# A change to a kernel

A Trainium2 kernel in raw Bass. Each change is traced through the code before it is run; then its result is given, and at the end why.

## The inputs

From the reference program:

~~~python
D_MODEL = 1024
BATCH = 1
SEQ = 512
DEPTH = 1
DEC_BATCH = 1
DEC_SEQ = 64
PAST_LEN = 256
CHUNK = 64
D_CONV = D_MODEL
CONV_A_WIDTH = 3
N_HEADS = 8
HEAD_K = 128
HEAD_V = 128
KEY_DIM = N_HEADS * HEAD_K
VAL_DIM = N_HEADS * HEAD_V
QKV_DIM = 2 * KEY_DIM + VAL_DIM
CONV_B_WIDTH = 4
D_FF = 4 * D_MODEL
N_ADA = 6
EPS = 1e-6
IN_SPLITS = (D_CONV, D_CONV, D_CONV, KEY_DIM, KEY_DIM, VAL_DIM, VAL_DIM, N_HEADS, N_HEADS, D_MODEL, D_MODEL)
D_IN = sum(IN_SPLITS)
kernel_name = 'hybrid_shortconv_gdn_stream_step'
_drawn_inputs = setup_inputs
def setup_inputs(seed: int = 0) -> dict:
    key = jax.random.key(seed)
    ks = jax.random.split(key, 32)
    nrm = lambda k, shape, s: jax.random.normal(k, shape, jnp.float32) * s
    L = DEPTH
    dt = jnp.exp(jax.random.uniform(ks[20], (L, N_HEADS), jnp.float32, np.log(1e-3), np.log(1e-1)))
    return {
        'x_prompt': nrm(ks[0], (BATCH, SEQ, D_MODEL), 1.0),
        'x_sample': nrm(ks[1], (DEC_BATCH, DEC_SEQ, D_MODEL), 1.0),
        'cache_conv_a': nrm(ks[2], (L, DEC_BATCH, CONV_A_WIDTH - 1, D_CONV), 1.0),
        'cache_conv_qkv': nrm(ks[3], (L, DEC_BATCH, CONV_B_WIDTH - 1, QKV_DIM), 1.0),
        'state_delta': nrm(ks[4], (L, DEC_BATCH, N_HEADS, HEAD_K, HEAD_V), 0.1),
        'c_prompt': nrm(ks[5], (BATCH, D_MODEL), 1.0),
        'c_sample': nrm(ks[6], (DEC_BATCH, D_MODEL), 1.0),
        'ada_w': nrm(ks[7], (L, D_MODEL, N_ADA * D_MODEL), D_MODEL ** -0.5),
        'ada_b': nrm(ks[8], (L, N_ADA * D_MODEL), 0.02),
        'norm1_g': 1.0 + nrm(ks[9], (L, D_MODEL), 0.02),
        'norm2_g': 1.0 + nrm(ks[10], (L, D_MODEL), 0.02),
        'w_in': nrm(ks[11], (L, D_MODEL, D_IN), D_MODEL ** -0.5),
        'conv_a_w': nrm(ks[12], (L, CONV_A_WIDTH, D_CONV), CONV_A_WIDTH ** -0.5),
        'conv_qkv_w': nrm(ks[13], (L, CONV_B_WIDTH, QKV_DIM), CONV_B_WIDTH ** -0.5),
        'a_log': jnp.log(jax.random.uniform(ks[14], (L, N_HEADS), jnp.float32, 1.0, 16.0)),
        'dt_bias': dt + jnp.log(-jnp.expm1(-dt)),
        'out_norm_g': 1.0 + nrm(ks[15], (L, HEAD_V), 0.02),
        'w_a_out': nrm(ks[16], (L, D_CONV, D_MODEL), D_CONV ** -0.5),
        'w_b_out': nrm(ks[17], (L, VAL_DIM, D_MODEL), VAL_DIM ** -0.5),
        'w_o': nrm(ks[18], (L, D_MODEL, D_MODEL), D_MODEL ** -0.5),
        'w_ff1': nrm(ks[19], (L, D_MODEL, D_FF), D_MODEL ** -0.5),
        'w_ff2': nrm(ks[21], (L, D_FF, D_MODEL), D_FF ** -0.5),
        'final_ada_w': nrm(ks[22], (D_MODEL, 2 * D_MODEL), D_MODEL ** -0.5),
        'final_ada_b': nrm(ks[23], (2 * D_MODEL,), 0.02),
        'final_norm_g': 1.0 + nrm(ks[24], (D_MODEL,), 0.02),
    }
def setup_inputs(seed=0):
    import zlib
    import numpy as np
    out = dict(_drawn_inputs(seed))
    spreads = {}
    factors = {'norm2_g': 4.569,
     'out_norm_g': 22.59,
     'final_norm_g': 28.458,
     'final_ada_b': 3.03,
     'cache_conv_a': 5.16}
    for name, (base, spread) in spreads.items():
        noise = np.random.default_rng([zlib.crc32(name.encode()), seed]).standard_normal(out[name].shape)
        drawn = base * np.exp(spread * noise) if base else spread * noise
        out[name] = __import__('jax').numpy.asarray(drawn.astype(out[name].dtype))
    for name, factor in factors.items():
        out[name] = (out[name] * factor).astype(out[name].dtype)
    return out
~~~

## The kernel

This version passes the check below. Parts that the changes do not touch are left out, as marked.

~~~python
import concourse.bass as bass
from concourse import mybir
from concourse.bass import ds
F32 = mybir.dt.float32
F32R = mybir.dt.float32r
ALU = mybir.AluOpType
ACT = mybir.ActivationFunctionType
P = 128
D = 1024
KT = D // P
TP, TS = 512, 64
T = TP + TS
HALF = T // 2
CH = 64
NCH = T // CH
H = 8
HP = H // 2
WA, WB = 3, 4
LEVELS = 6
NEXP = LEVELS - 1
EPS = 1e-6
NQKV = 24
# ... lines 23 to 37 left out
class Chain:
    def __init__(self, eng, sem):
        self.eng, self.sem, self.n, self.base = eng, sem, 0, 0
    def link(self, ins):
        ins.then_inc(self.sem, 1)
        self.n += 1
        self.wait()
    def wait(self):
        self.eng.wait_ge(self.sem, self.base + self.n)
    def note(self, ins):
        ins.then_inc(self.sem, 1)
        self.n += 1
    def loop(self, i, per):
        self.base, self.start, self.per = self.base + self.n + i * per, self.base + self.n, per
# ... lines 52 to 57 left out
def build(nc, t_in, t_out):
# ... lines 59 to 70 left out
        at = cur[0]
# ... lines 72 to 84 left out
    by_chunk = sb("by_chunk", [P, NQKV // 2, NCH, 2, CH], at=r_q)
    Qc, Kc, Vc = by_chunk[:, 0:HP], by_chunk[:, HP:2 * HP], by_chunk[:, 2 * HP:3 * HP]
# ... lines 87 to 95 left out
    ident = sb("ident", [P, P])
# ... lines 97 to 125 left out
    sq = sb("sq", [P, 4, T], at=r_u)
    sq_rows = sb("sq_rows", [P, T], at=r_u + 4 * T * 4)
    nb = sb("nb", [P, 2, 2, HP, CH], at=r_ds)
    vn = sb("vn", [P, HP, P], at=r_ds)
    o_tok = sb("o_tok", [P, HP, P], at=r_ds)
    mm = sb("mm", [P, 2, 2, HP, CH], at=r_ds + 4096)
    qd = sb("qd", [P, H, CH], at=r_ds + 8192)
    dec = sb("dec", [P, 2, HP, CH], at=r_ds + 10240)
    at_ = sb("at", [P, 2, HP, CH], at=r_ds + 12288)
    kbe = sb("kbe", [P, H, CH], at=r_ds + 12288)
    qkt = sb("qkt", [P, 2, HP, CH], at=r_ds + 14336)
# ... lines 137 to 140 left out
    vb = sb("vb", [P, HP, P], at=r_ds + 24576)
    nss, nln, nrm, cq = (sb(f"stat{i}", [P, NCH, HP], at=r_ds + 26624 + 160 * i) for i in range(4))
    st = sb("st", [P, H, P], at=r_ds + 27648)
# ... lines 144 to 149 left out
    og = [sb("og_0", [P, T], at=r_rows), sb("og_1", [P, T], at=r_ds + 29184)]
# ... lines 151 to 164 left out
    dp = nc.alloc_psum_tensor("dp", [P, 4, 512], F32)
    B0, B1, B2, B3 = (dp[:, i, :] for i in range(4))
    x_spill = nc.dram_tensor("x_spill", [P, KT, T], F32, kind="Internal").ap()
    shift_row = nc.dram_tensor("shift_row", [2, D], F32, kind="Internal").ap()
    gate_e = nc.dram_tensor("gate_e", [1, NCH, H, CH], F32, kind="Internal").ap()
    gate_g = nc.dram_tensor("gate_g", [2, NCH, HP, CH], F32, kind="Internal").ap()
    S = {}
# ... lines 172 to 193 left out
    GROUPS = [(2 * g, 2) for g in range(KT // 2)] + [(KT, 1)]
# ... lines 195 to 201 left out
    def wt(w, col, row=0):
# ... lines 203 to 214 left out
    def _(sp):
# ... lines 216 to 218 left out
        def load(n, group, j, src):
# ... lines 220 to 223 left out
            sp.dma_start(w_raw[:, j, :, :], src).then_inc(raw_full[j], 16)
        def row(name, src):
            at, n = VEC[name]
            sp.dma_start(vrows[at % P:at % P + n, at // P, :], src).then_inc(S["rows_in"], 16)
# ... lines 228 to 258 left out
        def decays(g):
# ... lines 260 to 262 left out
            for e in range(2):
                src = gate_g[e:e + 1, c0:c0 + n].rearrange("o c m i -> o (c m i)").to_broadcast([CH, n * HP * CH])
                sp.dma_start(dec[64 * e:64 * e + 64, 0:n].rearrange("p c m i -> p (c m i)"), src)\
                    .then_inc(S["decs_in"], 16)
        def grown(g):
            c0, n = GROUPS[g]
            sp.wait_ge(S["s_done"], c0 + 1)
            src = gate_e[:, c0:c0 + n].rearrange("o c h i -> o (c h i)").to_broadcast([P, n * H * CH])
            sp.dma_start(eg[:, 0:n].rearrange("p c h i -> p (c h i)"), src).then_inc(S["egs_in"], 16)
# ... lines 272 to 315 left out
    def _(pool):
        ch = Chain(pool, S["pool_own"])
# ... lines 318 to 326 left out
        ch.link(pool.affine_select(out=ident[:, :], in_=ident[:, :], compare_op=ALU.not_equal, fill=1.0, base=0,
                                   pattern=[[-1, P]], channel_multiplier=1))
# ... lines 329 to 338 left out
        pool.memset(o_ss[:, 0:1], 0.0).then_inc(S["acc_free"], 2)
# ... lines 340 to 372 left out
        def conv_edge(i, b):
            n = 2 * i + b
            pool.wait_ge(S["acc_free"], n + 1)
# ... lines 376 to 397 left out
        def blocks(g, levels):
            n = GROUPS[g][1]
            for l in levels:
# ... lines 401 to 404 left out
                elif l > 2:
                    pool.wait_ge(S["p1_ready"], g * NEXP + l - 2)
# ... lines 407 to 409 left out
        def zero(g, l):
            n = GROUPS[g][1]
            if l > 1:
                pool.wait_ge(S["x_ready"], g * NEXP + l - 1)
            elif g:
                pool.wait_ge(S["o_rstd"], GROUPS[g][0])
            pool.memset(cols(p1[:, 0:n].rearrange("p c h i -> p (c h i)"), l, 1), 0.0).then_inc(S["p1_zero"], 1)
        pool.wait_ge(S["conv_done"], NQKV)
        pool.wait_ge(S["acc_free"], NQKV + 2)
# ... lines 419 to 432 left out
        pool.wait_ge(S["s_done"], KT + 1)
        pool.dma_start(t_out["s_p"][0, 0].rearrange("h k v -> k h v"), st[:, :, :]).then_inc(S["s_out"], 16)
# ... lines 435 to 437 left out
        pool.dma_start(st[:, :, :], A["state_delta"][0, 0].rearrange("h k v -> k h v")).then_inc(S["s_in"], 16)
# ... lines 439 to 442 left out
        pool.wait_ge(S["s_done"], NCH + 1)
        pool.dma_start(t_out["s_s"][0, 0].rearrange("h k v -> k h v"), st[:, :, :]).then_inc(S["s_out"], 16)
# ... lines 445 to 467 left out
        for e in range(2):
            pool.dma_start(shift[:, e, :], shift_row[e:e + 1, :].to_broadcast([P, D])).then_inc(S["shift_in"], 16)
# ... lines 470 to 484 left out
    def _(pe):
        T_ = nc.tensor
# ... lines 487 to 552 left out
        T_.transpose(B2[:, 0:2 * KT], vrows[0:2 * KT, 0, :], ident[0:2 * KT, 0:2 * KT]).then_inc(S["c_t"], 1)
# ... lines 554 to 588 left out
        def gate_rows(k):
            for ap in (a_hi, a_lo):
                for h, bank in enumerate((B1, B2)):
                    last = T_.matmul(bank[:, 0:HALF], ab_both[:, k, :], ap[:, k, h * HALF:(h + 1) * HALF],
# ... lines 593 to 619 left out
        def square_rows(q):
# ... lines 621 to 624 left out
            for bank, c in ((B0, slice(0, TP)), (B1, slice(TP, T))):
                for j in range(4):
                    last = T_.matmul(bank[32 * j:32 * j + 4, 0:c.stop - c.start], one_of[:, 3 - q:7 - q], sq[:, j, c],
                                     start=(q == 0), stop=(q == 3))
            last.then_inc(S["ss_ready"], 1)
        def token_squares():
            pe.wait_ge(S["ss_rows"], 1)
            for c in range(NCH):
                for p in range(2):
                    sel = ident[:, :].rearrange("p (b e r) -> p e r b", b=2, e=2)[:, p, 0:4, :]
                    last = T_.matmul(B1[64 * p:64 * p + 64, 2 * P + 8 * c:2 * P + 8 * c + 8].rearrange("p (r b) -> p r b", b=2),
                                     sq_rows[:, c * CH:(c + 1) * CH], sel, start=True, stop=True)
            last.then_inc(S["ss_tok"], 1)
        def token_rows():
            pe.wait_ge(S["row_a"], 3)
            pe.wait_ge(S["pool_ready"], 1)
            for c in range(NCH):
                for p in range(2):
                    sel = ident[:, :].rearrange("p (q r) -> p q r", q=4)[:, 0:3, p:H:2]
                    last = T_.matmul(B2[64 * p:64 * p + 64, 12 * c:12 * c + 12].rearrange("p (q h) -> p q h", q=3),
                                     rows[:, c * CH:(c + 1) * CH], sel, start=True, stop=True)
            last.then_inc(S["tok_t"], 1)
        for n in range(4, NQKV):
            products(n, n % 2, a_hi, a_lo)
            if n % 4 == 2 and n < NQKV - 2:
                square_rows((n - 6) // 4)
            elif n == NQKV - 4:
                token_rows()
            elif n == NQKV - 3:
                token_squares()
        pe.wait_ge(S["tok_done"], 1)
        half = [slice(0, 64), slice(64, 128)]
        heads = [(p, hp, 2 * hp + p, half[p], half[1 - p]) for hp in range(HP) for p in range(2)]
        def o_turn(c):
            pe.wait_ge(S["o_normed"], c + 1)
            for hp in range(HP):
                last = T_.transpose(B0[:, hp * P:(hp + 1) * P], o_tok[:, hp, :], ident[:, :])
            last.then_inc(S["o_turned"], 1)
        def group_scores(g):
            c0, n = GROUPS[g]
            pe.wait_ge(S["acc_free"], 2 * KT + 2)
            pe.wait_ge(S["s_done"], c0 + 1)
            if c0:
                o_turn(c0 - 1)
            for e in range(n):
                for p, hp, h, b, o in heads:
                    last = T_.matmul((B2, B3)[e][b, hp * P:(hp + 1) * P], Kc[:, hp, c0 + e, p, :],
                                     by_chunk[:, hp:2 * HP:HP, c0 + e, p, :], start=True, stop=True)
            last.then_inc(S["kkqk_ready"], 1)
        def group_heads(g):
            return [(e, 4 * e + hp, p, hp, b, o) for e in range(GROUPS[g][1]) for p, hp, h, b, o in heads]
        def first_inverse(g):
            pe.wait_ge(S["mt_done"], g + 1)
            for e, at, p, hp, b, o in group_heads(g):
                T_.matmul(B2[b, at * CH:(at + 1) * CH], mm[b, 0, e, hp, :], id64[b, :], start=True, stop=True)
                last = T_.matmul(B3[o, at * CH:(at + 1) * CH], id64[b, :], mm[b, 0, e, hp, :], start=True, stop=True)
            last.then_inc(S["m0_ready"], 1)
            if g == 0:
                pe.wait_ge(S["nln_done"], 1)
                for p in range(2):
                    last = T_.matmul(B1[half[1 - p], P:P + NCH * HP], id64[half[p], :],
                                     nln[half[p], :, :].rearrange("p c h -> p (c h)"), start=True, stop=True)
                last.then_inc(S["nrm_ready"], 1)
        def step_p(g, l):
# ... lines 689 to 691 left out
            else:
                pe.wait_ge(S["m_done"], g * NEXP + l - 1)
            for e, at, p, hp, b, o in group_heads(g):
                last = T_.matmul(cols(B3[o, at * CH:(at + 1) * CH], l, 0), nb[b, l % 2, e, hp, :],
                                 cols(mm[b, 0, e, hp, :], l, 0), start=True, stop=True)
            last.then_inc(S["p1_ready"], 1)
        def step_x(g, l):
            pe.wait_ge(S["p1_done"], g * NEXP + l)
            pe.wait_ge(S["p1_zero"], g * NEXP + l)
            for e, at, p, hp, b, o in group_heads(g):
                if l < NEXP:
                    T_.matmul(cols(B2[b, at * CH:(at + 1) * CH], l, 0), mm[o, 1, e, hp, :], cols(p1[o, e, hp, :], l, 0),
                              start=True, stop=True)
                last = T_.matmul(cols(B3[o, at * CH:(at + 1) * CH], l, 1), p1[o, e, hp, :], cols(mm[o, 1, e, hp, :], l, 1),
                                 start=True, stop=True)
            last.then_inc(S["x_ready"], 1)
        def token_products(g, e):
            c = GROUPS[g][0] + e
            pe.wait_ge(S["acc_free"], NQKV + 2)
            pe.wait_ge(S["m_done"], (g + 1) * NEXP)
            pe.wait_ge(S["s_done"], c + 1)
            for hp in range(HP):
                last = T_.transpose(B3[:, hp * P:(hp + 1) * P], Vc[:, hp, c, :, :].rearrange("p e i -> p (e i)"), ident[:, :])
            last.then_inc(S["tr_ready"], 1)
            pe.wait_ge(S["qd_done"], c + 1)
            pe.wait_ge(S["o_normed"], c)
            if c == 0:
                pe.wait_ge(S["row_v"], 4)
            if c == KT:
                pe.wait_ge(S["s_in"], 16)
            for p, hp, h, b, o in heads:
                T_.matmul(B1[b, hp * P:(hp + 1) * P], qd[:, h, :], st[:, h, :], start=(hp == 0), stop=False,
                          skip_group_check=True)
            pe.wait_ge(S["kbe_done"], c + 1)
            pe.wait_ge(S["o_free"], GROUPS[g][0] + 1)
            for p, hp, h, b, o in heads:
                last = T_.matmul(B0[o, hp * P:(hp + 1) * P], kbe[:, h, :], st[:, h, :], start=True, stop=True)
            last.then_inc(S["ks_ready"], 1)
            for hp in range(HP):
                last = T_.transpose(B2[:, hp * P:(hp + 1) * P], Kc[:, hp, c, :, :].rearrange("p e i -> p (e i)"), ident[:, :])
            last.then_inc(S["kt_ready"], 1)
        def v_product(g, e):
            c = GROUPS[g][0] + e
            pe.wait_ge(S["rhs_done"], c + 1)
            if e == 1:
                o_turn(c - 1)
            for p, hp, h, b, o in heads:
                last = T_.matmul(B3[b, hp * P:(hp + 1) * P], mm[o, 1, e, hp, :], vb[o, hp, :], start=True, stop=True)
            last.then_inc(S["vn_ready"], 1)
        def o_product(g, e):
            c = GROUPS[g][0] + e
            pe.wait_ge(S["vn_done"], c + 1)
            for p, hp, h, b, o in heads:
                last = T_.matmul(B1[b, hp * P:(hp + 1) * P], qkt[b, e, hp, :], vn[b, hp, :], start=False,
                                 stop=(hp == HP - 1), skip_group_check=True)
            last.then_inc(S["o_ready"], 1)
            pe.wait_ge(S["kdt_done"], c + 1)
            for p, hp, h, b, o in heads:
                bank = (B2, B3)[p]
                last = T_.matmul(bank[:, hp * P:(hp + 1) * P], kdt[b, hp, :], vn[b, hp, :], start=True, stop=True)
            last.then_inc(S["ds_ready"], 1)
        PAIR = ((2, group_scores, ()), (8, first_inverse, ()),
                (10, step_p, (1,)), (12, step_x, (1,)), (16, step_p, (2,)), (18, step_x, (2,)),
                (22, step_p, (3,)), (24, step_x, (3,)), (28, step_p, (4,)), (30, step_x, (4,)),
                (34, step_p, (5,)), (36, step_x, (5,)), (39, token_products, (0,)), (42, v_product, (0,)),
                (44, o_product, (0,)), (52, token_products, (1,)), (55, v_product, (1,)), (57, o_product, (1,)))
        SINGLE = ((1, group_scores, ()), (5, first_inverse, ()),
                  (6, step_p, (1,)), (7, step_x, (1,)), (9, step_p, (2,)), (10, step_x, (2,)),
                  (12, step_p, (3,)), (13, step_x, (3,)), (15, step_p, (4,)), (16, step_x, (4,)),
                  (18, step_p, (5,)), (19, step_x, (5,)), (21, token_products, (0,)), (23, v_product, (0,)),
                  (25, o_product, (0,)))
        def mixed(g, n0, tiles, steps):
            k = 0
            for at, step, args in steps + ((tiles * KT, None, ()),):
                while k < at:
                    products(n0 + k // KT, k // KT % 2, a_hi, a_lo, k0=k % KT, k1=k % KT + 1)
                    k += 1
                if step:
                    step(g, *args)
        for g in range(KT // 2):
            late = (4, 2, 0, 0)[g]
            mixed(g, N_MIX + 8 * g, 8, tuple((at + late, step, args) for at, step, args in PAIR))
        mixed(KT // 2, N_TAIL, 4, SINGLE)
        o_turn(KT)
        def ada_reduce(r):
            pe.wait_ge(S["ada_row_sb"], 2 * r + 1)
            pe.wait_ge(S["ada_added"], 4 * KT * r)
            for g in range(2):
                for j in range(4):
                    last = T_.matmul(B2[32 * j:32 * j + 2, :], one_of[:, 3 - g:5 - g], ada_sum[:, g, 512 * j:512 * j + 512],
                                     start=(g == 0), stop=(g == 1))
            last.then_inc(S["ada_used"], KT)
        def ada_late(k):
# ... lines 785 to 792 left out
            for j in range(4):
                last = T_.matmul(B2[32 * j:32 * j + 2, :], c_act[:, k, :], w[:, 512 * j:512 * j + 512],
                                 start=(k == 0), stop=(k == KT - 1))
            last.then_inc(S["ada_used"], 1)
        for n in range(N_TAIL + 4, N_WA):
# ... lines 798 to 800 left out
            elif n == N_WA - 2:
                ada_columns(B3, mrow_l, 4)
        def total(m):
            pe.wait_ge(S["added"], (m + 1) * (KT - 2))
            for b in range(2):
# ... lines 806 to 809 left out
                for h, bank in enumerate((B0, B1)):
                    last = T_.matmul(bank[:, 0:HALF], ones[:, :], acc[:, b, h * HALF:(h + 1) * HALF],
# ... lines 812 to 821 left out
        for n in range(N_WO, N_WO + KT):
            products(n, n % 2, a_hi, a_lo, "y_split", 0)
            if n == N_WO + 1:
                ada_columns(B3, mrow_l, 6)
# ... lines 826 to 832 left out
        for q in range(3):
            group8(N_FF + 8 + 16 * q, a_hi, a_lo)
            if q == 0:
                ada_columns(B3, mrow_l, 8)
            group8(N_FF + 16 + 16 * q, f_hi[q % 2], f_lo[q % 2], "f_split", KT * q)
        def to_tokens(f):
# ... lines 839 to 841 left out
            for t in range(4):
                T_.transpose(dp[:, f % 2, t * P:(t + 1) * P], scaled_x[:, f % 2, t * P:(t + 1) * P], ident[:, :])
            T_.transpose(dp[0:TS, 2 + f % 2, 0:P], scaled_x[:, f % 2, TP:T], ident[:, :]).then_inc(S["z_ready"], 1)
# ... lines 845 to 875 left out
        nt = (WB - 1) * NQKV + (WA - 1) * KT
        pe.wait_ge(S["mod_done"], 3)
        pe.wait_ge(S["tails_done"], 2 + NQKV + KT)
        for g in range(2):
            T_.transpose(dp[0:nt, 2 + g, 0:P], tails[:, g, :], ident[:, :]).then_inc(S["tail_t"], 1)
# ... lines 881 to 898 left out
    def _(act):
        AC = nc.scalar.activation
        ch = Chain(act, S["act_own"])
# ... lines 902 to 904 left out
        def bank(b):
# ... lines 906 to 908 left out
        def row(name, src):
            at, n = VEC[name]
            act.dma_start(vrows[at % P:at % P + n, at // P, :], src).then_inc(S["c_in" if at < 2 * KT else "rows_in"], 16)
# ... lines 912 to 921 left out
        AC(scales[:, 2].rearrange("p k g -> p (k g)"), B2[:, 0:2 * KT], ACT.Exp, scale=-1.0).then_inc(S["cexp_done"], 1)
        act.wait_ge(S["consts"], 2)
        for t in range(5):
            n = P if t < 4 else TS
            act.wait_ge(x_full[t], 16)
            ch.link(AC(sq_out[0:n, :], x_tok[0:n, t, :], ACT.Square, accum_out=ms1[0:n, t:t + 1]))
        ch.wait()
        ch.link(AC(rstd_col, ms1, ACT.Ln, bias=bias[:, 2:3], scale=1.0 / D))
        AC(rstd_col, rstd_col, ACT.Exp, scale=-0.5).then_inc(S["rcol_done"], 1)
# ... lines 931 to 946 left out
        def modulated(k, r, b0, f):
            act.wait_ge(S["t_done"], k * KT + f + 1)
            t = norm_buf[f % 4]
            ch.link(AC(t[:, 0:TP], t[:, 0:TP], ACT.Identity, scale=scales[:, k, f, 0:1], bias=mod[:, r, b0 + f, 0:1]))
# ... lines 951 to 962 left out
        def gates(part):
            if part == 0:
                act.wait_ge(S["ab_ready"], 1)
                AC(ab_e[0:CH, 0:HALF], B1[CH:P, 0:HALF], ACT.Copy)
                AC(ab_e[0:CH, HALF:T], B2[CH:P, 0:HALF], ACT.Copy).then_inc(S["ab_low"], 1)
            elif part == 1:
                act.wait_ge(S["ab_sum"], 1)
                ch.note(AC(ab_sb[0:32, :], ab_sb[0:32, :], ACT.Identity, bias=bias[0:32, 0:1]))
                ch.link(AC(ab_sb[32:CH, :], ab_sb[32:CH, :], ACT.Copy, scale=-1.0))
                ln_exp()
                ch.note(AC(bias[0:H, 4:5], bias[0:H, 1:2], ACT.Exp))
                ch.link(AC(ab_e[0:CH, :], ab_sb[0:CH, :], ACT.Abs))
                ch.link(AC(ab_e[0:CH, :], ab_e[0:CH, :], ACT.Exp, scale=-1.0))
# ... lines 976 to 991 left out
            w_split(n + 2, group + (j + 2) // 4, (j + 2) % 4)
        def qkv_out(n, b, m, side):
            act.wait_ge(S["conv_done"], n + 1)
            AC(by_chunk[:, m, 0:KT, side, :], acc[:, b, 0:TP].rearrange("p (c i) -> p c i", i=CH), ACT.Silu)
            AC(by_chunk[:, m, KT, side, :], acc[:, b, TP + 3:T + 3], ACT.Silu).then_inc(S["acc_free"], 1)
        for n in range(4):
            qkv_in(n, 0, n)
            if n:
                qkv_out(n - 1, (n - 1) % 2, (n - 1) // 2, (n - 1) % 2)
                gates(n - 1)
        def square(t):
            act.wait_ge(S["acc_free"], t + 1 + 2)
            if t >= 4:
                act.wait_ge(S["ss_ready"], t // 4)
            AC(sq[:, t % 4, :].rearrange("p (c i) -> p c i", i=CH), by_chunk[:, t // 2, :, t % 2, :], ACT.Square)\
                .then_inc(S["sq_ready"], 1)
        for n in range(4, NQKV):
            qkv_in(n, n // 4, n % 4)
            qkv_out(n - 1, (n - 1) % 2, (n - 1) // 2, (n - 1) % 2 if n <= 2 * KT else n % 2)
            for t in ((0, 1, 2) if n == 4 else (n - 2,)):
                if t < 2 * KT:
                    square(t)
            if n == NQKV - 5:
                act.wait_ge(S["ss_ready"], 4)
                AC(sq_rows[:, 0:TP], B0, ACT.Copy)
                AC(sq_rows[:, TP:T], B1[:, 0:TS], ACT.Copy).then_inc(S["ss_rows"], 1)
        qkv_out(NQKV - 1, 1, NQKV // 2 - 1, 0)
        def free(n, group, j):
            w_split(n + 2, group + (j + 2) // 4, (j + 2) % 4)
        def evac(n, b, out, func=ACT.Copy, scale=1.0, also=None, value=0):
# ... lines 1022 to 1024 left out
            AC(halves(out), bank(b), func, scale=scale).then_inc(S["bank_free"], 1)
        def decay(g):
            n = GROUPS[g][1]
            act.wait_ge(S["dd_done"], g + 1)
            AC(dec[:, 0:n], dec[:, 0:n], ACT.Exp).then_inc(S["dec_done"], 1)
        def step_copy(g, l):
            n = GROUPS[g][1]
            act.wait_ge(S["p1_ready"], g * NEXP + l)
            AC(cols(p1[:, 0:n].rearrange("p c h i -> p (c h i)"), l, 0), cols(B3[:, 0:n * HP * CH], l, 0), ACT.Copy)\
                .then_inc(S["p1_done"], 1)
        def out_norm(c):
            act.wait_ge(S["o_ready"], c + 1)
            for hp in range(HP):
                ch.note(AC(o_sq[:, hp, :], B1[:, hp * P:(hp + 1) * P], ACT.Square, accum_out=o_ss[:, hp:hp + 1]))
            ch.wait()
            for hp in range(HP):
                ch.note(AC(o_ss[:, HP + hp:HP + hp + 1], o_ss[:, hp:hp + 1], ACT.Ln, bias=cq[:, c, hp:hp + 1],
# ... lines 1042 to 1044 left out
        def out_turned(c):
            act.wait_ge(S["o_turned"], c + 1)
            AC(Qc[:, :, c], B0.rearrange("p (h e i) -> p h e i", h=HP, e=2), ACT.Copy).then_inc(S["o_free"], 1)
# ... lines 1048 to 1050 left out
        ch.link(AC(nln[:, :, :], nss[:, :, :], ACT.Ln))
        AC(nln[:, :, :], nln[:, :, :], ACT.Exp, scale=0.5).then_inc(S["nln_done"], 1)
        act.wait_ge(S["spilled"], 16)
        act.wait_ge(S["tails_done"], NQKV + 2)
# ... lines 1055 to 1085 left out
        act.wait_ge(S["tails_done"], 2 + NQKV + KT)
# ... lines 1087 to 1106 left out
        def tail4(i, last=False):
# ... lines 1108 to 1125 left out
        def og_hi(t, e):
            act.wait_ge(S["og_done"], t + 1)
            AC(b_hi[:, t, :], og[e][:, :], ACT.Copy).then_inc(S["og_hi"], 1)
# ... lines 1129 to 1151 left out
        def squared(t, n, m):
# ... lines 1153 to 1155 left out
            AC(acc[:, min(t, 1), 0:T], xT[:, t, :], ACT.Square).then_inc(S["squared"], 1)
# ... lines 1157 to 1162 left out
        rstd(rstd2[:, :], (B0, B1), "ss_all", 1, 1.0 / D).then_inc(S["rstd_done"], 1)
# ... lines 1164 to 1207 left out
        def last_squared(part):
            c0, c1 = (0, CUT)[part], (CUT, T)[part]
            act.wait_ge(S["tmp_free"], 2 + 11 * KT + part)
            AC(acc[:, 1, c0:c1], xT[:, KT - 1, c0:c1], ACT.Square).then_inc(S["squared"], 1)
# ... lines 1212 to 1216 left out
        last = slice((KT - 1) * P, D)
# ... lines 1218 to 1232 left out
    def _(dve):
        V_ = nc.vector
        TT, TS_, STT = V_.tensor_tensor, V_.tensor_scalar, V_.scalar_tensor_tensor
        ch = Chain(dve, S["dve_own"])
# ... lines 1237 to 1244 left out
        V_.memset(B1, 0.0).then_inc(S["one_done"], 1)
# ... lines 1246 to 1261 left out
        for t in range(5):
            n = P if t < 4 else TS
            TS_(diag1[0:n, t, 0:n], ident[0:n, 0:n], rstd_col[0:n, t:t + 1], None, ALU.mult).then_inc(S["diag1_done"], 1)
        def columns(r, bk, bias_name, b0):
            dve.wait_ge(S["ada_t"], r)
            a0 = VEC[bias_name][0] + b0
            src = bk.rearrange("p (s j q) -> p j s q", s=4, j=4)[:, :, :, 0:2]
# ... lines 1269 to 1306 left out
        V_.tensor_copy(vecs[:, :], B3[:, 0:NVEC]).then_inc(S["vecs_done"], 1)
        dve.wait_ge(S["vecs_done"], 1)
        dve.wait_ge(S["ab_hi_done"], 1)
        TT(ab_lo, ab_raw[:, :, :], ab_hi.bitcast(F32), ALU.subtract).then_inc(S["ab_split"], 1)
        for h in range(2):
# ... lines 1312 to 1314 left out
            for f in range(4 * h, 4 * h + 4):
                dve.wait_ge(S["hi_split"], f + 1)
                TT(a_lo[:, f, :], norm_buf[f % 4], a_hi[:, f, :].bitcast(F32), ALU.subtract).then_inc(S["h_ready"], 1)
# ... lines 1318 to 1325 left out
        def gates(part):
            if part == 0:
                dve.wait_ge(S["ab_low"], 1)
                TT(ab_sb[0:CH, 0:HALF], B1[0:CH, 0:HALF], ab_e[0:CH, 0:HALF], ALU.add)
                TT(ab_sb[0:CH, HALF:T], B2[0:CH, 0:HALF], ab_e[0:CH, HALF:T], ALU.add).then_inc(S["ab_sum"], 1)
            elif part == 1:
                dve.wait_ge(S["row_a"], 1)
                ch.note(V_.memset(cmask[0:H, :], 1.0))
                ch.link(STT(ab_sp[0:CH, :], ab_sb[0:CH, :], 0.0, ab_e[0:CH, :], ALU.max, ALU.add))
# ... lines 1335 to 1338 left out
                ch.link(V_.tensor_tensor_scan(rows[0:H, :], cmask[0:H, :], row_g[0:H, :], 0.0, ALU.mult, ALU.add))
                rv = rows[0:H, :].rearrange("p (c i) -> p c i", i=CH)
                TT(row_g[0:H, :].rearrange("p (c i) -> p c i", i=CH), rv[:, :, CH - 1:CH].to_broadcast([H, NCH, CH]),
                   rv, ALU.subtract).then_inc(S["row_v"], 1)
        c0 = VEC["conv_qkv_w"][0]
        cw = vecs[:, c0:c0 + WB * NQKV].rearrange("p (j n) -> p j n", j=WB)
        W = TP + 3 + TS
        def conv(n, j, last=False):
# ... lines 1347 to 1351 left out
            dve.wait_ge(S["acc_free"], n + 1)
            ch.link(TS_(acc[:, b, 0:W], xp[:, b, 0:W], cw[:, 0, ds(n, 1)], None, ALU.mult))
            for tap in range(1, WB):
                ins = STT(acc[:, b, 0:W], xp[:, b, tap:tap + W], cw[:, tap, ds(n, 1)], acc[:, b, 0:W],
                          ALU.mult, ALU.add)
                if tap < WB - 1:
                    ch.link(ins)
# ... lines 1359 to 1366 left out
        V_.memset(st[:, :, :], 0.0).then_inc(S["s_done"], 1)
        with dve.Fori(2, NQKV // 4 - 1) as i:
# ... lines 1369 to 1371 left out
            ch.end(NQKV // 4 - 3)
        def tok(c, n, q):
            return tokv[:, c:c + n, 4 * q:4 * q + 4].unsqueeze(3)
        def decay(g):
            c0, n = GROUPS[g]
            dve.wait_ge(S["decs_in"], 32 * (g + 1))
            ch.link(TT(dec[:, 0:n], dec[:, 0:n], tok(c0, n, 0).to_broadcast([P, n, HP, CH]), ALU.subtract))
            flat = dec[:, 0:n].rearrange("p c h i -> p (c h) i")
            TT(flat, flat, neg[:, :].unsqueeze(1).to_broadcast([P, n * HP, CH]), ALU.add).then_inc(S["dd_done"], 1)
        for j in range(4):
            conv(NQKV - 4 + j, j, j == 3)
            if j == 1:
                dve.wait_ge(S["tok_t"], 1)
                V_.tensor_copy(tokv[:, :, :], B2[:, 0:NCH * 12].rearrange("p (c q) -> p c q", q=12))\
# ... lines 1386 to 1391 left out
        stats = B1[:, 2 * P:2 * P + 8 * NCH].rearrange("p (c g h) -> p c g h", c=NCH, g=2)
# ... lines 1393 to 1395 left out
        ch.link(V_.reciprocal(nrm[:, :, :], nss[:, :, :]))
        TT(tokv[:, :, 4:8], tokv[:, :, 4:8], nrm[:, :, :], ALU.mult).then_inc(S["row_v"], 1)
        V_.memset(bias[:, 7:8], 0.0).then_inc(S["u_done"], 1)
        dve.wait_ge(S["row_v"], 3)
        def scaled_decay(g):
            c0, n = GROUPS[g]
            dve.wait_ge(S["dec_done"], g + 1)
            ch.link(TT(at_[:, 0:n], dec[:, 0:n], tok(c0, n, 1).to_broadcast([P, n, HP, CH]), ALU.mult))
        def scores(g):
            n = GROUPS[g][1]
            dve.wait_ge(S["kkqk_ready"], g + 1)
            v = dp[:, 2:2 + n, :].rearrange("p c (h e i) -> p c h e i", h=HP, e=2)
            TT(at_[:, 0:n], v[:, :, :, 1, :], at_[:, 0:n], ALU.mult).then_inc(S["at_done"], 1)
            TT(qkt[:, 0:n], v[:, :, :, 0, :], dec[:, 0:n], ALU.mult)
        def start_inverse(g):
            n = GROUPS[g][1]
            dve.wait_ge(S["nb_done"], g * LEVELS + 1)
            TT(mm[:, 0, 0:n].rearrange("p c h i -> p (c h) i"), nb[:, 0, 0:n].rearrange("p c h i -> p (c h) i"),
               id64[:, :].unsqueeze(1).to_broadcast([P, n * HP, CH]), ALU.add).then_inc(S["mt_done"], 1)
# ... lines 1415 to 1418 left out
        def first_copy(g):
            n = GROUPS[g][1]
# ... lines 1421 to 1424 left out
        def step_add(g, l):
            n = GROUPS[g][1]
            dve.wait_ge(S["x_ready"], g * NEXP + l)
            for t in range(0 if l < NEXP else 1, 2):
                m = cols(mm[:, t, 0:n].rearrange("p c h i -> p (c h i)"), l, t)
                last = TT(m, m, cols(dp[:, 2 + t, 0:n * HP * CH], l, t), ALU.add)
            last.then_inc(S["m_done"], 1)
            dve.wait_ge(S["m_done"], g * NEXP + l)
        def with_state(g, e):
            c = GROUPS[g][0] + e
            dve.wait_ge(S["egs_in"], 16 * (g + 1))
            dve.wait_ge(S["nb_done"], (g + 1) * LEVELS)
            if c:
                dve.wait_ge(S["ks_ready"], c)
            TT(kbe[:, :, :].rearrange("p (m s) i -> p m s i", s=2), Kc[:, :, c], eg[:, e].rearrange("p (m s) i -> p m s i", s=2), ALU.mult).then_inc(S["kbe_done"], 1)
            TT(qd[:, :, :].rearrange("p (m s) i -> p m s i", s=2), Qc[:, :, c], eg[:, e].rearrange("p (m s) i -> p m s i", s=2), ALU.mult).then_inc(S["qd_done"], 1)
        def heads(bank):
            return bank.rearrange("p (h d) -> p h d", h=HP)
        def rhs(g, e):
            c = GROUPS[g][0] + e
            dve.wait_ge(S["tr_ready"], c + 1)
            ch.link(TT(vb[:, :, :], heads(B3), nrm[:, c, :].unsqueeze(2).to_broadcast([P, HP, P]), ALU.mult))
            dve.wait_ge(S["ks_ready"], c + 1)
            TT(vb[:, :, :], vb[:, :, :], heads(B0), ALU.subtract).then_inc(S["rhs_done"], 1)
            dve.wait_ge(S["kt_ready"], c + 1)
            TT(kdt[:, :, :], heads(B2), tok(c, 1, 2)[:, 0].to_broadcast([P, HP, P]), ALU.mult).then_inc(S["kdt_done"], 1)
        def new_values(c):
            dve.wait_ge(S["vn_ready"], c + 1)
            TT(vn[:, :, :], heads(B3), tok(c, 1, 1)[:, 0].to_broadcast([P, HP, P]), ALU.mult).then_inc(S["vn_done"], 1)
        def state(g, e):
            c = GROUPS[g][0] + e
            dve.wait_ge(S["ds_ready"], c + 1)
            for h in range(H):
                hp, bk = h // 2, (B2, B3)[h % 2]
                last = STT(st[:, h, :], st[:, h, :], eg[:, e, h, CH - 1:CH], bk[:, hp * P:(hp + 1) * P], ALU.mult, ALU.add)
            last.then_inc(S["s_done"], 1)
            dve.wait_ge(S["s_done"], c + 2)
        def o_scaled(c):
            dve.wait_ge(S["o_rstd"], c + 1)
            TT(o_tok[:, :, :], heads(B1), o_ss[:, HP:2 * HP].unsqueeze(2).to_broadcast([P, HP, P]), ALU.mult)\
# ... lines 1465 to 1469 left out
        def product(i):
            dve.wait_ge(S["bank_free"], N_MIX + 4 * i + 1 + 3)
            dve.wait_ge(S["pads_a"], i + 1)
            dve.wait_ge(S["tails_done"], 2 + NQKV + i)
            TT(acc[:, 0, 2:2 + TP], xp[:, 0, 0:TP], xp[:, 1, 0:TP], ALU.mult)
            TT(acc[:, 0, 4 + TP:4 + T], xp[:, 0, TP:T], xp[:, 1, TP:T], ALU.mult).then_inc(S["prod_done"], 1)
        def taps(i):
            dve.wait_ge(S["prod_done"], i + 1)
            ch.link(TS_(acc[:, 1, 0:WM], acc[:, 0, 0:WM], caw[:, 0, i:i + 1], None, ALU.mult))
            ch.link(STT(acc[:, 1, 0:WM], acc[:, 0, 1:1 + WM], caw[:, 1, i:i + 1], acc[:, 1, 0:WM], ALU.mult, ALU.add))
            STT(acc[:, 1, 0:WM], acc[:, 0, 2:2 + WM], caw[:, 2, i:i + 1], acc[:, 1, 0:WM], ALU.mult, ALU.add)\
                .then_inc(S["prod_free"], 1)
        def gated(i):
            dve.wait_ge(S["bank_free"], N_MIX + 4 * i + 2 + 3)
            dve.wait_ge(S["prod_free"], i + 2)
            TT(U[:, i, 0:TP], acc[:, 1, 0:TP], xp[:, 0, 0:TP], ALU.mult)
            TT(U[:, i, TP:T], acc[:, 1, TP + 2:T + 2], xp[:, 0, TP:T], ALU.mult).then_inc(S["u_done"], 1)
        for g in range(KT // 2):
# ... lines 1488 to 1491 left out
            if g == 0:
                dve.wait_ge(S["nrm_ready"], 1)
                V_.tensor_copy(nrm[:, :, :], B1[:, P:P + NCH * HP].rearrange("p (c h) -> p c h", c=NCH))\
                    .then_inc(S["row_v"], 1)
                dve.wait_ge(S["row_v"], 4)
            lo_split(n0 + 2, 2)
            step_add(g, 1)
            product(i)
            step_add(g, 2)
            lo_split(n0 + 3, 3)
            step_add(g, 3)
            lo_split(n0 + 4, 0)
            taps(i)
            decay(g + 1)
            step_add(g, 4)
            lo_split(n0 + 5, 1)
            with_state(g, 0)
            step_add(g, 5)
            gated(i)
            rhs(g, 0)
            lo_split(n0 + 6, 2)
            new_values(i)
            with_state(g, 1)
            state(g, 0)
            o_scaled(i)
            lo_split(n0 + 7, 3)
            rhs(g, 1)
            product(i + 1)
            new_values(i + 1)
            lo_split(n0 + 8, 0)
            state(g, 1)
# ... lines 1523 to 1536 left out
        with_state(g, 0)
# ... lines 1538 to 1545 left out
        V_.memset(B2, 0.0).then_inc(S["ada_row_sb"], 1)
        def ada_piece(m):
# ... lines 1548 to 1551 left out
            for g in range(2):
# ... lines 1553 to 1555 left out
                else:
                    dve.wait_ge(S["ada_added"], 2 * m + g - 3)
                    STT(out, w, c_act[:, k, g:g + 1], out, ALU.mult, ALU.add).then_inc(S["ada_added"], 1)
# ... lines 1559 to 1562 left out
        for j in range(3):
# ... lines 1564 to 1567 left out
            if j == 2:
                columns(1, B3, "ada_b", 16).then_inc(S["mod_done"], 1)
        for t in range(KT):
            dve.wait_ge(S["u_hi"], t + 1)
            TT(a_lo[:, t, :], U[:, t, :], a_hi[:, t, :].bitcast(F32), ALU.subtract).then_inc(S["u_split"], 1)
        lo_split(N_WA + 1, 1)
        og_g = vec("out_g")
        dve.wait_ge(S["s_out"], 32)
        dve.wait_ge(S["o_free"], NCH + 1)
        for t in range(KT):
            b, n = t % 2, N_WA + t
            dve.wait_ge(S["bank_free"], n + 1 + 2)
            STT(xT[:, t, :], xT[:, t, :], 1.0, xp[:, b, 0:T], ALU.add, ALU.mult).then_inc(S["tmp_free"], 1)
            lo_split(n + 2, (t + 2) % 4)
            if t % 2 == 0:
                dve.wait_ge(S["og_split"], t + 1)
                for e in range(2):
                    STT(og[e][:, :].rearrange("p (c i) -> p c i", i=CH), Qc[:, t // 2, :, e, :], og_g,
                        V[:, t + e, :].rearrange("p (c i) -> p c i", i=CH), ALU.mult, ALU.mult)\
                        .then_inc(S["og_done"], 1)
            else:
                for e in range(2):
                    dve.wait_ge(S["og_hi"], t + e)
                    TT(b_lo[:, t - 1 + e, :], og[e][:, :], b_hi[:, t - 1 + e, :].bitcast(F32), ALU.subtract)\
                        .then_inc(S["og_split"], 1)
            ada_piece(2 * KT + 2 + t)
        V_.memset(B2, 0.0).then_inc(S["ada_row_sb"], 1)
        for t in range(KT):
            b, n = t % 2, N_WB + t
            dve.wait_ge(S["bank_free"], n + 1 + 2)
            ins = STT(acc[:, b, 0:T], K[:, t, :], 1.0, xp[:, b, 0:T], ALU.add, ALU.mult)
            ins.then_inc(S["tmp_free"], 1)
            dve.wait_ge(S["tmp_free"], 2 + KT + t + 1)
            TT(acc[:, b, 0:T], acc[:, b, 0:T], xT[:, t, :], ALU.add).then_inc(S["y_done"], 1)
# ... lines 1602 to 1605 left out
            TT(a_lo[:, t, :], acc[:, b, 0:T], a_hi[:, t, :].bitcast(F32), ALU.subtract).then_inc(S["y_split"], 1)
        dve.wait_ge(S["mod_done"], 1)
        dve.wait_ge(S["x_back_in"], 16)
        def add_square(t, m):
            if 0 < t < KT - 1:
                dve.wait_ge(S["squared"], KT * m + t + 1)
                TT(acc[:, 0, 0:T], acc[:, 0, 0:T], acc[:, 1, 0:T], ALU.add).then_inc(S["added"], 1)
                dve.wait_ge(S["added"], m * (KT - 2) + t)
        for t in range(KT):
            n, b = N_WO + t, t % 2
            dve.wait_ge(S["bank_free"], n + 1 + 2)
            for g, c in GR:
                last = STT(xT[:, t, c], xp[:, b, c], mod[:, 1, t, g:g + 1], x_back[:, t, c], ALU.mult, ALU.add)
# ... lines 1619 to 1621 left out
            if t == 2:
                ch.link(columns(2, B3, "ada_b", 32))
                scale_of(1, 2, 0, "norm2_g").then_inc(S["mod_done"], 1)
                dve.wait_ge(S["mod_done"], 2)
                V_.memset(B2, 0.0).then_inc(S["ada_row_sb"], 1)
# ... lines 1627 to 1632 left out
        def ff1(q, n0):
            with dve.Fori(0, 2) as i:
                for j in range(4):
                    n, b, t = n0 + 4 * i + j, j % 2, 4 * i + j
                    dve.wait_ge(S["bank_free"], n + 1 + 2)
                    STT(acc[:, b, 0:T], xp[:, b, 0:T], 0.0, xp[:, b, 0:T], ALU.max, ALU.mult).then_inc(S["tmp_free"], 1)
                    lo_split(n + 2, (j + 2) % 4)
                    dve.wait_ge(S["f_hi_done"], KT * q + t + 1)
                    TT(f_lo[q % 2][:, t, :], acc[:, b, 0:T], f_hi[q % 2][:, t, :].bitcast(F32), ALU.subtract)\
                        .then_inc(S["f_split"], 1)
        def add_residual(t, b):
            for g, c in GR:
                last = STT(xT[:, t, c], xp[:, b, c], mod_c(t, g), xT[:, t, c], ALU.mult, ALU.add)
# ... lines 1646 to 1656 left out
        for q in range(3):
            ff1(q + 1, N_FF + 8 + 16 * q)
            if q == 0:
                ch.link(columns(3, B3, "final_b", 0))
# ... lines 1661 to 1669 left out
        def last_residual(g, c0, c1):
            return STT(xT[:, KT - 1, c0:c1], xp[:, 1, c0:c1], mod_c(KT - 1, g), xT[:, KT - 1, c0:c1], ALU.mult, ALU.add)
        def y_rows(t):
            STT(z_tok[:, t, :], z_tok[:, t, :], rstd3[:, t:t + 1], shift[:, 0, :], ALU.mult, ALU.add).then_inc(S["y_vec"], 1)
# ... lines 1674 to 1687 left out
        STT(z_smp[0:TS, :], z_smp[0:TS, :], rstd3[0:TS, 4:5], shift[0:TS, 1, :], ALU.mult, ALU.add).then_inc(S["y_vec"], 1)
# ... lines 1689 to 1711 left out
~~~

## The check

Each version is built for the chip and then run in the instruction-level simulator with its race detector on. The run must end, and the outputs must be finite and agree with the reference within bounds. A version can fail by a data race, a semaphore race, a deadlock, NaN or inf, wrong values, a read of memory that it has not written, or a refusal by the build. The simulator fills memory that was never written with NaN and refuses most reads of bytes that still belong to an earlier tile. The race detector takes semaphore waits and drains, with what follows from them, as order. Queue order serves between TensorE's matmuls and transposes, except in the row-tile case below; on another engine it does not order a compute instruction's write after an earlier compute instruction's read, whatever the distance. It also counts as data races, when nothing orders them, two engines on one PSUM bank and 32-partition quadrant, reads included; two matmuls from different row tiles of one tiling mode into one bank and quadrant; and two Pool instructions in which different Q7 cores both read or both write the same 16 partitions, the cores being counted from each operand's start partition. A wait on an engine's compute instruction covers its earlier compute instructions. Most reads of SBUF or PSUM bytes last written under another tensor's name are refused, padding included.

## Change 1, to the kernel above

~~~diff
--- before.py
+++ after.py
@@ -720,7 +720,7 @@
             if c == KT:
                 pe.wait_ge(S["s_in"], 16)
             for p, hp, h, b, o in heads:
-                T_.matmul(B1[b, hp * P:(hp + 1) * P], qd[:, h, :], st[:, h, :], start=(hp == 0), stop=False,
+                T_.matmul(B1[half[p ^ hp % 2], hp * P:(hp + 1) * P], qd[:, h, :], st[:, h, :], start=(hp == 0), stop=False,
                           skip_group_check=True)
             pe.wait_ge(S["kbe_done"], c + 1)
             pe.wait_ge(S["o_free"], GROUPS[g][0] + 1)
@@ -742,7 +742,7 @@
             c = GROUPS[g][0] + e
             pe.wait_ge(S["vn_done"], c + 1)
             for p, hp, h, b, o in heads:
-                last = T_.matmul(B1[b, hp * P:(hp + 1) * P], qkt[b, e, hp, :], vn[b, hp, :], start=False,
+                last = T_.matmul(B1[half[p ^ hp % 2], hp * P:(hp + 1) * P], qkt[b, e, hp, :], vn[b, hp, :], start=False,
                                  stop=(hp == HP - 1), skip_group_check=True)
             last.then_inc(S["o_ready"], 1)
             pe.wait_ge(S["kdt_done"], c + 1)
@@ -1003,7 +1003,8 @@
             act.wait_ge(S["acc_free"], t + 1 + 2)
             if t >= 4:
                 act.wait_ge(S["ss_ready"], t // 4)
-            AC(sq[:, t % 4, :].rearrange("p (c i) -> p c i", i=CH), by_chunk[:, t // 2, :, t % 2, :], ACT.Square)\
+            slot = t % 4 if t >= KT or t % 4 < 2 else 5 - t % 4
+            AC(sq[:, slot, :].rearrange("p (c i) -> p c i", i=CH), by_chunk[:, t // 2, :, t % 2, :], ACT.Square)\
                 .then_inc(S["sq_ready"], 1)
         for n in range(4, NQKV):
             qkv_in(n, n // 4, n % 4)
@@ -1582,7 +1583,7 @@
             if t % 2 == 0:
                 dve.wait_ge(S["og_split"], t + 1)
                 for e in range(2):
-                    STT(og[e][:, :].rearrange("p (c i) -> p c i", i=CH), Qc[:, t // 2, :, e, :], og_g,
+                    STT(og[e][:, :].rearrange("p (c i) -> p c i", i=CH), Qc[:, t // 2, :, e ^ t // 2 % 2, :], og_g,
                         V[:, t + e, :].rearrange("p (c i) -> p c i", i=CH), ALU.mult, ALU.mult)\
                         .then_inc(S["og_done"], 1)
             else:
~~~

### Trace

1. The hunks in order.
- Hunk 1, `token_products`: the `qd @ st` matmul writes `B1[half[p ^ hp % 2], hp*P:(hp+1)*P]`. `%` binds tighter than `^`, so the halves swap for odd hp.
- Hunk 2, `o_product`: the same swap for `qkt @ vn`; the operands stay on partitions `b`.
- Hunk 3, `square`: for t < 8, `sq` slots 2 and 3 swap.
- Hunk 4, `og`: reads `Qc[:, t//2, :, e ^ (t//2 % 2), :]`.

2. Hunk 1, written-bits. The order is (hp0,p0), (hp0,p1), (hp1,p0), … `start` is set for hp0 only. (hp0,p0) clears bank 1 on partitions 0-63, and (hp0,p1) clears it on 64-127. (hp1,p0) then writes 64-127, columns 128-255, where the bits are clear, so it overwrites. (hp3,p1) writes half `1^1=0`, columns 384-511. Each (half, column block) is written once. These operands span 128 partitions, so there is one row tile. Sound.

3. Hunk 2, accumulation. Head (p,hp) lands on the region hunk 1 gave it, the bits there are set, and it adds. Between the two, `o_turn` writes B0 and the other matmuls write B0, B2 and B3, so nothing printed clears bank 1.

4. Hunk 2, row tiles. `qkt[b, e, hp, :]` and `vn[b, hp, :]` start at partition 0 for p=0 and at 64 for p=1. The contraction is 64, so the row tile follows p. The Trainium skill, "TensorE: Matmul & The Clock Gate", says the tile row comes from the operands' start partition and the column from the output's start partition. Chunk c=0:
- hp0,p0: row 0, output 0-63, columns 0-127
- hp0,p1: row 64, output 64-127, columns 0-127
- hp1,p0: row 0, output 64-127, columns 128-255
- hp1,p1: row 64, output 0-63, columns 128-255
- hp2,p0: row 0, output 0-63
- hp3,p1: row 64, output 0-63

Before the change, row 0 wrote only quadrants 0-1 of B1 and row 64 only quadrants 2-3. The other 64-row matmuls keep that pairing per bank: `step_p` sends row `b` to `B3[o]` throughout, and `kdt` picks `(B2, B3)[p]`.

5. Does anything order (hp0,p1) and (hp1,p0)? Both are 64×64 tiles into bank 1, quadrants 2-3, from rows 64 and 0. The loop has one wait ahead of it, `pe.wait_ge(S["vn_done"], c + 1)`, and one increment after it, `last.then_inc(S["o_ready"], 1)`. No wait or drain lies between the eight matmuls. The check excludes queue order across row tiles. The Trainium skill, "PSUM — Partial Sum Buffer", says different row tiles of one tiling mode writing one bank × quadrant collide and that a different address in that bank × quadrant does not avoid it. The disjoint columns therefore give no protection. The conflict is present in every chunk, starting at c=0.

6. Legality of hunk 2. An output half different from the operand half already occurs in `T_.matmul(B3[b, …], mm[o, 1, e, hp, :], vb[o, hp, :])`. Starts are 0 or 64 and the output is 128 fp32 columns, inside one bank. No build refusal follows from the printed lines.

7. Downstream layout. `out_norm` squares `B1[:, hp*P:(hp+1)*P]` per partition, and its `Ln` takes bias `cq[:, c, hp]`. `cq` must therefore be swapped for odd hp, which is hunk 3's purpose. Tile t maps to hp = t//2, side t%2. t=2 (hp1, side 0) goes to slot 3 and t=3 to slot 2. t=6 goes to slot 3 and t=7 to slot 2. t=0,1,4,5 and t≥8 are unchanged. `square_rows(q)` puts slot j at row 32j+q. In `sel`, partition = 64b+32e+r, so e = j%2 and b = j//2. Swapping slots 2 and 3 swaps e for b=1, which is odd hp, for the Q tiles only. The lines forming `cq` from `stats` are left out.

8. Hunk 3, ordering of `sq`. Slot reuse is guarded by `act.wait_ge(S["ss_ready"], t // 4)`, which covers all four slots of the previous quad. t=6 writes slot 3 after `ss_ready` ≥ 1. Within a quad each slot is still written once. `square_rows` reads all four slots and its waits are left out. The count of `sq_ready` per quad is unchanged. No new fault shows here.

9. Hunk 4. `o_turn` transposes `o_tok[:, hp, :]`, so partition half becomes `e` in `Qc`. For odd hp, side e holds head p = e^1. t=0: hp0, index e. t=2: hp1, index e^1, paired with `V[:, 2+e]`, head 2+e. t=6: hp3, index e^1. The bytes read per t are the same set, still behind `o_free` ≥ NCH+1. The values are consistent.

10. Weighing. The relayout is arithmetically consistent across the four hunks, and the written-bits hold. The fault found is step 5: unordered matmuls from row tiles 0 and 64 into the same quadrants of B1. It holds on every schedule and is met in the first `o_product(0, 0)`. The forecast is a data race, as a PSUM bank conflict.

Verdict before the run: it fails with a data race (chance of passing: 4 in 100).

### Result

The version failed with a data race.

~~~text
PsumBankConflict: PSUM bank conflict (core 0): PE WRITE(dp) and the earlier PE WRITE(dp) both use PSUM bank 5, partitions 64-95, and nothing orders them: the earlier instruction is PE instruction #1942 and engine PE is only synchronized with PE instructions through #1928. PSUM collision: two Tensor Engine matmuls from different row tiles (stationary operands at SBUF partitions 64 and 0, tiling mode 64x64) write the same PSUM bank quadrant (partitions 64-127 and 64-127) without ordering. The PE array runs different row tiles of one tiling mode concurrently; on trn2 this is NRT error 1004 (PSUM_COLLISION) at 4 or more fp32 columns per matmul and silently wrong sums at 1-2 columns.
Prior Instruction I-3451 :  PE Matmult out=[dt.float32@dp_set+131584:[[2048, 64], [1, 128]]] in=[dt.float32@vn_102_set+32768:[[512, 64], [1, 128]], dt.float32@qkt_109_set+32768:[[512, 64], [1, 64]]] start_tensor_calc=False stop_tensor_calc=False tile_size=(64, 64) tile_position=(64, 64) 
Current Instruction I-3452 :  PE Matmult out=[dt.float32@dp_set+131712:[[2048, 64], [1, 128]]] in=[dt.float32@vn_102_set+128:[[512, 64], [1, 128]], dt.float32@qkt_109_set+64:[[512, 64], [1, 64]]] start_tensor_calc=False stop_tensor_calc=False tile_size=(64, 64) tile_position=(0, 64) 
~~~

## Trying a fix

Step 5 found it. Instruction #1942 (I-3451) is (hp0,p1): row tile 64, offset 131584. I-3452 is (hp1,p0): row tile 0, offset 131712. PE waits reach only #1928. Hunk 2's output swap set it off. A repair must order the even-hp matmuls before the odd-hp ones; inside either parity, each half of B1 has one row tile.

~~~diff
--- before.py
+++ after.py
@@ -742,7 +742,12 @@
             c = GROUPS[g][0] + e
             pe.wait_ge(S["vn_done"], c + 1)
-            for p, hp, h, b, o in heads:
-                last = T_.matmul(B1[half[p ^ hp % 2], hp * P:(hp + 1) * P], qkt[b, e, hp, :], vn[b, hp, :], start=False,
-                                 stop=(hp == HP - 1), skip_group_check=True)
+            for odd in range(2):
+                for p, hp, h, b, o in heads:
+                    if hp % 2 == odd:
+                        last = T_.matmul(B1[half[p ^ odd], hp * P:(hp + 1) * P], qkt[b, e, hp, :], vn[b, hp, :], start=False,
+                                         stop=(hp == HP - 1), skip_group_check=True)
+                if not odd:
+                    last.then_inc(S["nrm_ready"], 1)
+                    pe.wait_ge(S["nrm_ready"], c + 2)
             last.then_inc(S["o_ready"], 1)
             pe.wait_ge(S["kdt_done"], c + 1)
~~~

The wait between parities completes rows 0 and 64 before they exchange halves. `nrm_ready` stands at 1 after `first_inverse(0)`, so chunk c raises it to c + 2. The DVE wait for 1 precedes `vn_done`, hence every new increment. PE waits on work already issued, so no deadlock follows. Written bits, `o_ready` and the final stop flags keep their meaning. The remaining risks are an unprinted use of `nrm_ready` and wrong values from the unprinted `cq` lines; both look small. Chance of passing: 88 in 100.

The patched version passed the check.

The run confirms the repair: the race is gone, and no second fault showed in the simulator (the patched version was not run on a chip). The patch cures the fault and keeps all four hunks; the hunks passed together, so none is proven alone. It gives up the overlap of the odd-hp matmuls with the even-hp ones. The risk that the forecast saw in the left-out lines, over `nrm_ready` and `cq`, did not show. "A repair must order the even-hp matmuls before the odd-hp ones" is too strict: a covering wait or an explicit drain between the two parities is enough, and the odd-hp matmuls could equally come first.

## Why change 1 failed

The deciding rule is in the message and in the Trainium skill, "PSUM — Partial Sum Buffer": software must order writes from different row tiles of one tiling mode into one bank × quadrant, and queue order does not do it. Before the change, `B1[b, …]` gave each half of B1 one row tile within the loop.

A chip would be harmed: both sources give error 1004 from 4 fp32 columns per matmul, and these write 128 (not run on a chip).

The trace in hindsight. Step 5 decided it and named the reported pair.

Step 4 has two false statements. "row 0 wrote only quadrants 0-1 of B1" holds inside `o_product` alone. `first_inverse` writes `B1[half[1 - p], …]` from `id64[half[p], :]`, so row 0 also writes quadrants 2-3; `pe.wait_ge(S["row_v"], 4)` orders that write. "keep that pairing per bank" fails for `B3[o]`, which `step_p` writes from row `b` and `step_x` from row `o`, with the `p1_done` wait between them.

The build accepted the operands, which settles step 6. Step 3 rested on the left-out `products`, step 7 on the left-out `one_of` and `cq` lines, and step 8 on left-out waits. The patched version ran with all four hunks in place and its outputs agreed with the reference, which bears out steps 7 to 9 as a whole.

To carry over. When a change moves the output partitions of matmuls that contract over fewer than 128 partitions, list the operand start partition, bank and output quadrants of each matmul between two waits. Two row tiles of one tiling mode on one bank and quadrant need a wait or a drain between them that covers the earlier matmul, even with disjoint columns.
